# A change to a kernel

A Trainium2 kernel in Tile. Each change is traced through the code before it is run; then its result is given, and at the end why.

## The inputs

From the reference program:

~~~python
D_MODEL = 1024
BATCH = 1
SEQ = 1024
DEPTH = 1
DEC_BATCH = 8
DEC_SEQ = 1
PAST_LEN = 8192
PAGE_SIZE = 128
N_META = 16
D_MIX = D_MODEL
HG_WIDTH = D_MIX // 2
HG_HEAD_DIM = 128
HG_HEADS = HG_WIDTH // HG_HEAD_DIM
HG_CHUNK = 64
SSM_WIDTH = D_MIX - HG_WIDTH
SSM_HEAD_DIM = 64
SSM_HEADS = SSM_WIDTH // SSM_HEAD_DIM
SSM_GROUPS = 2
SSM_STATE = 128
SSM_CHUNK = 128
CONV_WIDTH = 4
CONV_DIM = SSM_WIDTH + 2 * SSM_GROUPS * SSM_STATE
D_FF = 2816
D_IN_PROJ = 4 * HG_WIDTH + SSM_WIDTH + CONV_DIM + SSM_HEADS
SPLITS = (HG_WIDTH, 2 * HG_WIDTH, 3 * HG_WIDTH, 4 * HG_WIDTH,
          4 * HG_WIDTH + SSM_WIDTH, 4 * HG_WIDTH + SSM_WIDTH + CONV_DIM)
EPS = 1e-6
kernel_name = 'hymba_hgrn2_mamba2_macaron_step'
_drawn_inputs = setup_inputs
def setup_inputs(seed: int = 0) -> dict:
    key = jax.random.key(seed)
    ks = jax.random.split(key, 32)
    f32 = jnp.float32
    def nrm(k, shape, scale):
        return scale * jax.random.normal(k, shape, f32)
    L = DEPTH
    dt0 = jnp.exp(jax.random.uniform(ks[20], (L, SSM_HEADS), f32, math.log(1e-3), math.log(1e-1)))
    return {
        'x_prompt': nrm(ks[0], (BATCH, SEQ, D_MODEL), 1.0),
        'x_sample': nrm(ks[1], (DEC_BATCH, DEC_SEQ, D_MODEL), 1.0),
        'state_hgrn': nrm(ks[2], (L, DEC_BATCH, HG_HEADS, HG_HEAD_DIM, HG_HEAD_DIM), 0.3),
        'state_ssm': nrm(ks[3], (L, DEC_BATCH, SSM_HEADS, SSM_HEAD_DIM, SSM_STATE), 0.1),
        'state_conv': nrm(ks[4], (L, DEC_BATCH, CONV_WIDTH - 1, CONV_DIM), 1.0),
        'meta_tokens': nrm(ks[5], (N_META, D_MODEL), 1.0),
        'lb_logits': nrm(ks[6], (L + 1, HG_WIDTH), 0.5),
        'norm_ffn1': 1.0 + nrm(ks[7], (L, D_MODEL), 0.02),
        'w_ffn1_gate': nrm(ks[8], (L, D_MODEL, D_FF), D_MODEL ** -0.5),
        'w_ffn1_up': nrm(ks[9], (L, D_MODEL, D_FF), D_MODEL ** -0.5),
        'w_ffn1_down': nrm(ks[10], (L, D_FF, D_MODEL), D_FF ** -0.5),
        'norm_mix': 1.0 + nrm(ks[11], (L, D_MODEL), 0.02),
        'w_in': nrm(ks[12], (L, D_MODEL, D_IN_PROJ), D_MODEL ** -0.5),
        'hg_norm': 1.0 + nrm(ks[13], (L, HG_WIDTH), 0.02),
        'conv_w': nrm(ks[14], (L, CONV_WIDTH, CONV_DIM), CONV_WIDTH ** -0.5),
        'conv_b': nrm(ks[15], (L, CONV_DIM), 0.01),
        'dt_bias': dt0 + jnp.log(-jnp.expm1(-dt0)),
        'a_log': jnp.log(jax.random.uniform(ks[21], (L, SSM_HEADS), f32, 1.0, 16.0)),
        'd_skip': 1.0 + nrm(ks[16], (L, SSM_HEADS), 0.1),
        'ssm_norm': 1.0 + nrm(ks[17], (L, SSM_WIDTH), 0.02),
        'w_out': nrm(ks[18], (L, D_MIX, D_MODEL), D_MIX ** -0.5),
        'norm_ffn2': 1.0 + nrm(ks[19], (L, D_MODEL), 0.02),
        'w_ffn2_gate': nrm(ks[22], (L, D_MODEL, D_FF), D_MODEL ** -0.5),
        'w_ffn2_up': nrm(ks[23], (L, D_MODEL, D_FF), D_MODEL ** -0.5),
        'w_ffn2_down': nrm(ks[24], (L, D_FF, D_MODEL), D_FF ** -0.5),
        'norm_final': 1.0 + nrm(ks[25], (D_MODEL,), 0.02),
    }
def setup_inputs(seed=0):
    import zlib
    import numpy as np
    out = dict(_drawn_inputs(seed))
    spreads = {}
    factors = {'norm_ffn1': 4.262,
     'hg_norm': 8.0,
     'conv_b': 4.043,
     'ssm_norm': 5.452,
     'norm_ffn2': 8.0,
     'norm_final': 2.804}
    for name, (base, spread) in spreads.items():
        noise = np.random.default_rng([zlib.crc32(name.encode()), seed]).standard_normal(out[name].shape)
        drawn = base * np.exp(spread * noise) if base else spread * noise
        out[name] = __import__('jax').numpy.asarray(drawn.astype(out[name].dtype))
    for name, factor in factors.items():
        out[name] = (out[name] * factor).astype(out[name].dtype)
    return out
~~~

## The kernel

This version passes the check below. Parts that the changes do not touch are left out, as marked.

~~~python
import math
from contextlib import ExitStack
import concourse.bass as bass
import concourse.tile as tile
from concourse import mybir
from concourse.masks import make_identity
from concourse._compat import with_exitstack
F32 = mybir.dt.float32
F32R = mybir.dt.float32r
U8 = mybir.dt.uint8
AF = mybir.ActivationFunctionType
ALU = mybir.AluOpType
PSUM = bass.MemoryType.PSUM
DRAM = bass.MemoryType.DRAM
P = 128
D = 1024
KT = D // P
NM = 16
SEQ = 1024
TP = NM + SEQ
NS = 8
T = TP + NS
DFF = 2816
EPS = 1e-6
Q = T // 4
# ... lines 26 to 36 left out
class Pack:
    def __init__(self, K, tag="s"):
        self.K = K
        self.tag = tag
        self.left = 0
    def tile(self, shape, dt=F32):
        n = 1
        for s in shape[1:]:
            n *= s
        if n > self.left:
            self.cur = self.K.slot(self.tag)
            self.left = SW
        t = self.cur[: shape[0], SW - self.left : SW - self.left + n]
        self.left -= n
        if len(shape) == 3:
            t = t.rearrange("p (a b) -> p a b", a=shape[1])
        elif len(shape) == 4:
            t = t.rearrange("p (a b c) -> p a b c", a=shape[1], b=shape[2])
        return t
class Core:
    def __init__(self, ctx, tc):
        self.nc = tc.nc
        self.tc = tc
        ent = ctx.enter_context
        self.const = ent(tc.tile_pool(name="const", bufs=1))
        self.wsp = ent(tc.tile_pool(name="wsp", bufs=6))
        self.tmp = ent(tc.tile_pool(name="tmp", bufs=2))
        self.sml = ent(tc.tile_pool(name="sml", bufs=2))
        self.mis = ent(tc.tile_pool(name="mis", bufs=4, space=PSUM))
        self.dram = ent(tc.tile_pool(name="dr", bufs=1, space=DRAM))
        self.big = ent(tc.tile_pool(name="big", bufs=1))
        self.n = 0
        self.junk = None
        self.tokens(T)
        self.banks_ = ent(ExitStack())
        self.banks(1)
    def tokens(self, n):
# ... lines 74 to 81 stand in the diff
            self.nc.vector.tensor_copy(c.rearrange("p (a b) -> p a b", a=2), self.ones[1][:, None, :].broadcast_to([P, 2, P]))
            self.junk = c, self.psum()[:, :256]
        c, ps = self.junk
        for _ in range(n):
            self.nc.tensor.matmul(ps, c[:, :P], c, start=True, stop=True)
    def uid(self, s):
        self.n += 1
        return f"{s}_{self.n}"
    def slot(self, tag, w=SW, dt=F32):
        t = self.big.tile([P, SW], dt, tag=tag, name=self.uid(tag), bufs=SLOTS[tag])
        return t[:, :w]
    def t(self, w=CW):
        t = self.tmp.tile([P, 2 * Q], F32, tag="t", name=self.uid("t"), bufs=9)
        return t[:, :w]
# ... lines 96 to 104 stand in the diff
    def psm(self):
        return self.mis.tile([P, 512], F32, tag="mis", name=self.uid("mis"))
    def pack(self, tag="s"):
        return Pack(self, tag)
    def ws(self, dt=F32R):
        return self.wsp.tile([P, 1024], dt, tag="ws", name=self.uid("ws"))
# ... lines 111 to 118 left out
    def split_w(self, raw, t=None):
        t = self.ws() if t is None else t
# ... lines 121 to 126 left out
    def mm3(self, ps, whi, wlo, xhi, xlo, first, last, more=False):
        mm = self.nc.tensor.matmul
        mm(ps, whi, xhi, start=first, stop=False, skip_group_check=more)
        mm(ps, whi, xlo, start=False, stop=False, skip_group_check=more)
        mm(ps, wlo, xhi, start=False, stop=last, skip_group_check=more)
    def rstd(self, out, ps, w, after=None):
        nc = self.nc
        if after is not None:
# ... lines 135 to 142 left out
        def newton():
            nc.vector.scalar_tensor_tensor(q, r, -1.0, r, ALU.mult, ALU.mult)
            nc.vector.scalar_tensor_tensor(q, ps, EPS, q, ALU.add, ALU.mult)
            nc.vector.scalar_tensor_tensor(out, q, 3.0 * 2.0 ** (-2.0 / 3.0), r, ALU.add, ALU.mult)
        return newton
class Rms:
    def __init__(self, K, v, scale):
        self.K, self.v, self.scale = K, v, scale
        self.w = v.shape[1] // 4
    def root(self):
        K, w = self.K, self.w
# ... lines 154 to 170 left out
        K, w = self.K, self.w
# ... lines 172 to 174 left out
class Norm:
    def __init__(self, K, h, spread=None):
        self.K, self.h, self.spread = K, h, spread
        self.rt = {}
        self.sq = {}
        self.newton = {}
# ... lines 181 to 184 left out
    def add(self, k, q):
        K = self.K
        hs = self.h[k][:, q * self.K.Q : q * self.K.Q + self.K.Q]
        if q not in self.sq:
            self.sq[q] = K.t(self.K.Q)
            self.an = K.nc.scalar.activation(self.sq[q], hs, AF.Square)
        else:
            t = K.t(self.K.Q)
            self.an = K.nc.scalar.activation(t, hs, AF.Square)
            K.nc.gpsimd.tensor_add(self.sq[q], self.sq[q], t)
    def begin(self, q, table=True):
        K = self.K
# ... lines 197 to 207 left out
        K = self.K
# ... lines 209 to 223 left out
class Spread:
    def __init__(self, K):
        self.K = K
        self.t = None
    def tile(self):
        if self.t is None:
            self.t = self.K.slot("u", self.K.T)
        return self.t
    def quarter(self, q):
        return self.tile()[:, q * self.K.Q : q * self.K.Q + self.K.Q]
    def lanes(self, n, cs):
        return self.tile().rearrange("p (c n t) -> p n c t", c=2, n=2)[:, n, cs]
def new_x(K):
    K.xhi, K.xlo = ([K.slot("u", T, F32R) for k in range(KT)] for i in range(2))
def plain_x(K, norm, wcol, q):
    cs = slice(q * K.Q, q * K.Q + K.Q)
# ... lines 240 to 248 left out
ORDER = (1, 6, 2, 5, 7, 3, 4)
class Blocks:
    def __init__(self, K, half):
        self.K, self.half = K, half
        self.b, self.op = {}, {}
    def new(self, p):
# ... lines 255 to 263 left out
    def sum_(self, p):
# ... lines 265 to 271 left out
        hi = self.K.slot("u", self.K.T, F32R)
# ... lines 273 to 275 left out
        hi = self.op[p][0]
        lo = self.K.slot("u", self.K.T, F32R)
        self.op[p] = hi, lo
        self.K.nc.vector.tensor_sub(lo, self.src(p), hi.bitcast(F32))
def proj(K, wh, wl, evac, chunks=CHUNKS):
# ... lines 281 to 289 left out
class Fill:
    def __init__(self, K, units):
        self.K = K
        self.units = units
        self.done = set()
        self.jobs, self.period, self.n = [], 1, 0
        self.steps = self.run()
    def run(self):
        K = self.K
        def load(i):
# ... lines 300 to 323 left out
class Steps:
    def __init__(self):
        self.steps = []
        self.at = {}
    def before(self, i, fn):
        self.at.setdefault(max(i, 0), []).append(fn)
    def add(self, mm, post=None):
        self.steps.append((mm, post))
    def also(self, fn):
        mm, post = self.steps[-1]
        self.steps[-1] = (mm, lambda: (post and post(), fn()))
    def run(self):
        for i, (mm, post) in enumerate(self.steps):
            for fn in self.at.pop(i, ()):
                fn()
            mm()
            if post:
                post()
        for i in sorted(self.at):
            for fn in self.at[i]:
                fn()
class Left:
    def __init__(self, K, srcs, n, apart=()):
        self.K, self.n, self.apart = K, n, apart
        self.srcs = dict(zip((1, 7, 4, 2), srcs))
        self.raw, self.w = {}, {}
    def load(self, p):
        self.raw[p] = self.K.raw(self.n * P)
        self.K.nc.sync.dma_start(self.raw[p].rearrange("p (k c) -> p k c", k=self.n), self.srcs[p])
    def sum_(self, p):
        x, y, op = {5: (7, 4, ALU.add), 6: (5, 1, ALU.subtract), 7: (1, 7, ALU.subtract), 3: (2, 6, ALU.subtract)}[p]
        if p not in self.raw:
            self.raw[p] = (self.K.t if p in self.apart else self.K.raw)(self.n * P)
# ... lines 357 to 359 left out
        self.K.nc.scalar.copy(self.w[p][:, : self.n * P], self.raw[p])
    def lo(self, p):
        w, t = self.n * P, self.w[p]
        self.K.nc.vector.tensor_sub(t[:, 512 : 512 + w], self.raw[p], t[:, :w].bitcast(F32))
# ... lines 364 to 377 stand in the diff
        ks = slice(k * K.Q, k * K.Q + K.Q)
# ... lines 379 to 386 stand in the diff
        if (b, cs) not in self.ps:
            K = self.K
            if len(cs) == 2:
                self.ps[b, cs] = K.psum2()[:, :, :self.K.Q]
            else:
                self.ps[b, cs] = (K.psm() if mis and b == 7 else K.psum())[:, None, :self.K.Q]
        return self.ps[b, cs]
    def step(self, S, p, c, cs, mis=False):
        def mm():
# ... lines 396 to 405 stand in the diff
                self.step(S, p, c, (0, 1))
def halves(t):
    return t.rearrange("p (c t) -> p c t", c=2)
def pair(K, S, wg, wu, f, ops, spread, hid, late_r, tight, first=None):
    nc = K.nc
    fs = slice(f * P, f * P + P)
    s0 = len(S.steps)
    tm = {}
    left = Left(K, [wg[:, 0:4, fs], wu[:, 0:4, fs], wu[:, 4:8, fs], wg[:, 4:8, fs]], 4)
    def temp(n, cs):
        if n not in tm:
            tm[n] = halves(K.t(2 * K.Q))
        return tm[n][:, cs]
    def times_r(n, i, cs, src=None):
        t = temp(n, cs)
        nc.vector.tensor_mul(t, t if src is None else src, spread.lanes(i, cs))
        return t
    def post(p, cs, b):
        if p == 1:
            nc.scalar.copy(temp("z", cs), b)
        elif p == 6:
            nc.vector.tensor_add(temp("v", cs), b, temp("z", cs))
        elif p == 2 and f == 0:
            nc.scalar.copy(temp("g0", cs), b)
        elif p == 2:
            t = times_r("g0", 0, cs, b)
            nc.scalar.activation(t, t, AF.Silu)
        elif p == 5:
            nc.vector.tensor_add(temp("x", cs), b, temp("v", cs))
        elif p == 7:
            nc.vector.tensor_add(temp("u1", cs), b, temp("x", cs))
        elif p == 3:
            nc.vector.tensor_add(temp("g1", cs), b, temp("v", cs))
            if f == 0:
                return
            silu(1, cs)
            times_r("u1", 1, cs)
        else:
            nc.vector.tensor_add(temp("u0", cs), b, temp("v", cs))
            if f == 0:
                return
            times_r("u0", 0, cs)
            for n in range(2):
                product_(n, cs)
    def silu(n, cs):
        t = times_r(f"g{n}", n, cs)
        nc.scalar.activation(t, t, AF.Silu)
# ... lines 453 to 459 left out
        Unit(K, left.w, [o.op for o in ops], 4, post).both(S)
        return
    late = {}
# ... lines 463 to 469 left out
    order = first(S, left)
    unit = Unit(K, left.w, [o.op for o in ops], 4, post_first)
# ... lines 472 to 475 left out
    cs = slice(0, 2)
    for i, (fn, *args) in enumerate(((silu, 0, cs), (silu, 1, cs), (times_r, "u0", 0, cs), (product_, 0, cs), (times_r, "u1", 1, cs), (product_, 1, cs))):
        S.before(s0 + late_r + i, lambda fn=fn, args=args: fn(*args))
class Plain:
    def __init__(self, K, w, ops, spread, hid, keep):
        self.K, self.w, self.ops, self.spread, self.hid, self.keep = K, w, ops, spread, hid, keep
        self.g = [None, None]
        self.u = [None, None]
    def place(self, t, n):
        if t[n] is None:
            if t is self.u and self.keep:
                t[n] = halves(self.box()[:, n * 2 * self.K.Q : n * 2 * self.K.Q + 2 * self.K.Q])
            else:
                t[n] = halves(self.K.t(2 * self.K.Q))
        return t[n]
    def box(self):
        if not self.hid:
            self.hid.append(self.K.slot("s", self.K.T))
        return self.hid[0]
    def add(self, S):
        K = self.K
        left = {1: (1, 7, 0), 12: (1, 7, 1), 2: (2, 4, 0), 3: (2, 4, 1)}
        for c, order in enumerate(((1, 2, 12, 3), (1, 12, 2, 3))):
            ps = {}
            for p in order:
                n = left[p][2]
                for i in range(2):
                    def mm(p=p, i=i, n=n, c=c, ps=ps):
                        if p in (1, 12):
                            ps[i, n] = K.psum()[:, : K.Q]
                        product(K, ps[i, n], self.w.w[left[p][i]], self.ops[c].op[p], 4, p in (1, 12), p in (2, 3))
                    def post(i=i, n=n, c=c, ps=ps):
                        if i == 0:
                            K.nc.scalar.copy(self.place(self.g, n)[:, c], ps[i, n])
                        else:
                            K.nc.vector.tensor_copy(self.place(self.u, n)[:, c], ps[i, n])
                    S.add(mm, post if p in (2, 3) else None)
    def late(self, S, at):
        nc = self.K.nc
        cs = slice(0, 2)
        def silu(n):
            g = self.g[n]
            nc.vector.tensor_mul(g, g, self.spread.lanes(n, cs))
            nc.scalar.activation(g, g, AF.Silu)
        def scale(n):
            u = self.u[n]
            nc.vector.tensor_mul(u, u, self.spread.lanes(n, cs))
        def times(n):
            out = halves(self.box()[:, n * 2 * self.K.Q : n * 2 * self.K.Q + 2 * self.K.Q])
# ... lines 525 to 531 stand in the diff
        self.K, self.ops = K, ops
    def jobs(self, S, at):
        K = self.K
        nc = K.nc
        b, hi, lo = {}, {}, {}
# ... lines 537 to 539 left out
        def join(n, a, c):
            b[n] = K.t(w)
            h, l = self.ops[c].op[3]
            nc.vector.tensor_add(b[n], part(h, a).bitcast(F32), part(l, a).bitcast(F32))
        def sub(n, x, y):
            nc.vector.tensor_sub(b[n], b[x], b[y])
# ... lines 546 to 555 left out
        todo = [
            [(join, 5, 0, 0)],
            [(join, 7, 0, 1), (sub, 5, 7, 5)],
            [(cast, 5), (join, 6, 1, 1)],
            [(low, 5), (sub, 7, 6, 7)],
            [(sub, 6, 6, 5), (cast, 7)],
            [(low, 7), (cast, 6)],
            [(low, 6), (join, 4, 1, 0)],
            [(sub, 4, 4, 6), (cast, 4)],
            [(low, 4)],
        ]
        for i, fns in enumerate(todo):
            for fn, *args in fns:
                S.before(at + i, lambda fn=fn, args=args: fn(*args))
    def right(self, m):
        if m in self.op:
            return self.op[m]
        a, c = {1: (0, 0), 2: (1, 0), 3: (1, 1)}[m]
        w = 2 * self.K.Q
        return tuple(t[:, a * w : a * w + w] for t in self.ops[c].op[3])
class Third:
# ... lines 577 to 597 stand in the diff
        h0, h1 = slice(0, 2 * P), slice(2 * P, 4 * P)
        if i == 0:
            self.r = self.K.t(512)
            sub(self.r[:, h0], x[:, h0], y[:, h0])
            add(y[:, h0], y[:, h0], y[:, h1])
        elif i == 1:
            sub(self.r[:, h1], y[:, h0], x[:, h0])
        else:
            sub(x[:, h1], x[:, h1], self.r[:, h1])
    def src(self, i):
        x, y = (l.raw[3] for l in self.lefts)
        return {0: x, 1: self.r, 2: y, 3: x[:, 2 * P :]}[i]
    def hi(self, i):
        src = self.src(i)
# ... lines 612 to 614 left out
        src, t = self.src(i), self.w[i]
        w = src.shape[1]
        self.K.nc.vector.tensor_sub(t[:, 512 : 512 + w], src, t[:, :w].bitcast(F32))
    def mm(self, m):
        K = self.K
        t, o = {1: (0, 0), 2: (0, 256), 7: (1, 0), 6: (1, 256), 5: (2, 0), 4: (2, 256), 3: (3, 0)}[m]
        b = {2: 1, 3: 5, 4: 7}.get(m, m)
        if b not in self.ps:
            self.ps[b] = K.psm()[:, : K.Q]
        x = self.sub.right(m)
        for k in range(2):
            ks = slice(k * K.Q, k * K.Q + K.Q)
            wh, wl = (self.w[t][:, d + o + k * P : d + o + k * P + P] for d in (0, 512))
            K.mm3(self.ps[b], wh, wl, x[0][:, ks], x[1][:, ks], m == b and k == 0, k == 1, m != b)
    def post(self, m):
        K = self.K
        nc, ps = K.nc, self.ps
        if m == 1:
            self.v = halves(K.t(2 * K.Q))
            nc.scalar.copy(self.v[:, 0], ps[1])
        elif m == 6:
            nc.vector.tensor_add(self.v[:, 0], ps[6], self.v[:, 0])
        elif m == 2:
            q = K.slot("s", 4 * K.Q)
            self.q = [halves(q[:, f * 2 * K.Q : f * 2 * K.Q + 2 * K.Q]) for f in range(2)]
            nc.scalar.copy(self.q[0][:, 0], ps[1])
        elif m == 5:
            nc.vector.tensor_add(self.v[:, 1], ps[5], self.v[:, 0])
            nc.vector.tensor_add(self.q[1][:, 1], ps[7], self.v[:, 1])
        elif m == 3:
# ... lines 645 to 710 stand in the diff
class Hidden:
# ... lines 712 to 719 stand in the diff
        def val(p):
            return b[p] if p in b else block({1: 0, 12: 1, 2: 2, 3: 3}[p])
        def sub(p, x, y):
            s = {5: 0, 6: 0, 7: 1, 4: 1}[p]
            if s not in t:
# ... lines 725 to 731 stand in the diff
    def jobs(self, S, i, hid, e0, e1):
        sub, store = self.parts(i, hid)
        ks = (1, 3, 5) if i < FP - 1 else (1, 2, 3)
        for at, args in zip((e0 + 1, *(e1 + k for k in ks)), ((5, 12, 1), (6, 3, 5), (7, 3, 12), (4, 2, 6))):
            S.before(at, lambda args=args: sub(*args))
# ... lines 737 to 753 stand in the diff
        def load(g, c):
            i, n = GROUPS[g]
            op[c][g] = K.slot("u", n * self.K.Q, F32R), K.slot("u", n * self.K.Q, F32R)
            K.nc.sync.dma_start(op[c][g][1].bitcast(F32), self.d[p][:, c, i : i + n].rearrange("p n t -> p (n t)"))
# ... lines 758 to 763 left out
        for (g, c), l, s in zip([(g, c) for g in range(3) for c in range(2)], *at):
            S.before(l, lambda g=g, c=c: load(g, c))
# ... lines 766 to 768 left out
def down(K, S, wdv, hidden, src, h, after):
    nc = K.nc
    s0 = len(S.steps)
    hs = []
    sums, w = {}, {}
# ... lines 774 to 777 left out
    def residual(o, at):
        box = []
        def load():
# ... lines 781 to 783 left out
        S.before(at - 8, load)
        S.before(at, lambda: nc.vector.tensor_add(h[o], h[o], box[0]))
    for o in range(KT):
        residual(o, s0 + 74 + 5 * o)
    def pieces(p, j, g, b, tag, late=0):
        i0, n = GROUPS[g]
        raw = {}
        def load(a):
# ... lines 792 to 794 left out
        def val(x):
            return raw[x] if x in raw else sums[j, g]
        def sum_(x, y, op):
            if p == 5:
                if (j % 2, g) == (0, 0):
                    sums["slots"] = [K.slot("u", 1024) for _ in range(3)]
                sums[j, g] = sums["slots"][g][:, j % 2 * 512 : j % 2 * 512 + n * P]
            nc.vector.tensor_tensor(raw[22] if p == 7 else sums[j, g], val(x), val(y), op)
        def hi():
            src = val({1: 11, 7: 22, 4: 22, 2: 12}.get(p, 0))
            w[p, j, g] = K.ws() if tag is None else K.slot(tag, 1024, F32R)
# ... lines 806 to 811 left out
        for a in {1: (11,), 5: (21, 22), 6: (11,), 7: (22,), 3: (12,), 4: (22,), 2: (12,)}[p]:
            S.before(b - 13, lambda a=a: load(a))
        if p in (5, 6, 7, 3):
            x, y = {5: (21, 22), 6: (0, 11), 7: (22, 0), 3: (12, 0)}[p]
            S.before(b - 9, lambda: sum_(x, y, ALU.add if p == 5 else ALU.subtract))
        S.before(b - 8 + late, hi)
        S.before(b - 7 + late, lo)
    def matmuls(p, j, g, c, op, ps):
        product(K, ps, w[p, j, g], op[c][g], GROUPS[g][1], g == 0, g == 2)
    def post(p, j, cs, b):
        if p == 1:
            tiles(j)
            for i in range(2):
                for n in range(2):
                    nc.scalar.mul(hs[2 * j + i][:, cs, n], b, 0.5)
            return
        for i, n in {5: ((0, 1), (1, 1)), 6: ((0, 1), (1, 0), (1, 1)), 7: ((1, 0), (1, 1)), 3: ((0, 1),), 4: ((1, 0),), 2: ((0, 0),)}[p]:
            t = hs[2 * j + i][:, cs, n]
            nc.vector.scalar_tensor_tensor(t, b, 0.5, t, ALU.mult, ALU.add)
        for i, n in {3: ((0, 1), (1, 1)), 4: ((1, 0),), 2: ((0, 0),)}.get(p, ()):
            if then:
                for c in range(cs.start, cs.stop):
                    then(2 * j + i, 2 * c + n)
    for a, p in enumerate(DORDER):
        b = s0 + 24 * a
        if a == 0:
            at = [b + k for k in (-14, -11, -11, -9, -9, -7)], [b + k for k in (-9, -8, -6, -4, -3, -2)]
        else:
            at = [b - 22 + 3 * m for m in range(6)], [b - 16 + k for k in (0, 3, 6, 9, 11, 13)]
        op = hidden.load(S, p, at)
        if a < 6:
            for j in range(KT // 2):
                box = []
                for g in range(3):
                    pieces(p, j, g, b + 6 * j + 2 * g, None)
                    for c in range(2):
                        def mm(p=p, j=j, g=g, c=c, op=op, box=box):
                            if not box:
                                box.append(K.psum2()[:, :, :K.Q])
                            matmuls(p, j, g, c, op, box[0][:, c])
                        S.add(mm, (lambda p=p, j=j, box=box: post(p, j, slice(0, 2), box[0])) if (g, c) == (2, 1) else None)
        else:
            S.before(b, lambda: K.banks(1))
# ... lines 855 to 858 left out
            for c in range(2):
                for j in range(KT // 2):
                    box = []
                    for g in range(3):
                        def mm(p=p, j=j, g=g, c=c, op=op, box=box):
                            if not box:
                                box.append((K.psum() if c or j else K.psm())[:, :K.Q])
                            matmuls(p, j, g, c, op, box[0])
                        S.add(mm, (lambda p=p, j=j, c=c, box=box: post(p, j, slice(c, c + 1), box[0][:, None])) if g == 2 else None)
def ffn(K, wg, wu, wd, ops, spread, src, first, after, late_r, plain=False):
    NF = DFF // P
    wgv = wg.rearrange("(k p) c -> p k c", p=P)
    wuv = wu.rearrange("(k p) c -> p k c", p=P)
    wdv = wd.rearrange("(f p) c -> p f c", p=P)
    E = mybir.EngineType
    with K.tc.manual_schedule(engines={E.PE, E.DVE, E.Activation, E.SP}):
        S = Steps()
        S.before(32 if plain else 14, lambda: K.banks(2))
        hidden = Hidden(K)
        if plain:
            hid = [[], []]
            lefts = [Left(K, [w[:, k : k + 4, f * P : f * P + P] for w, k in ((wgv, 0), (wuv, 0), (wuv, 4), (wgv, 4))], 4) for f in range(2)]
            first(S, *lefts)
            for f in range(2):
                p = Plain(K, lefts[f], ops, spread, hid[f], f == 1)
                p.add(S)
                p.late(S, late_r + 6 * f)
# ... lines 886 to 902 stand in the diff
    return h
def constants(K, a):
    nc = K.nc
    cst = K.const
    K.ident = cst.tile([P, P], F32, name="ident")
    make_identity(nc, K.ident)
    K.ones = {}
    for n in (1, D):
        K.ones[n] = cst.tile([P, P], F32, name=f"ones{n}")
        nc.vector.memset(K.ones[n], 1.0 / n)
    K.eps = cst.tile([P, 1], F32, name="eps")
    nc.vector.memset(K.eps, EPS)
    K.lna = cst.tile([P, 1], F32, name="lna")
# ... lines 916 to 928 left out
    K.col = K.const.tile([P, n - 8], F32, name="col")
    K.pc = {name: K.col[:, o - 8 : o - 8 + r] for name, (o, r) in off.items()}
# ... lines 931 to 940 left out
    K.st, K.st0 = K.pack(), K.pack("u")
    K.tri = cst.tile([P, P], F32, name="tri")
    nc.gpsimd.affine_select(K.tri, K.ones[1], pattern=[[1, P]], compare_op=ALU.is_ge, fill=0.0, base=0, channel_multiplier=-1)
    K.mid = cst.tile([P, 32], U8, name="mid")
    for r in range(0, P, 32):
        nc.gpsimd.tensor_copy(K.mid[r : r + 32], K.ident[r : r + 32, r : r + 32])
    K.mask = {}
# ... lines 948 to 957 left out
        K.mask[m] = u
# ... lines 959 to 966 left out
    K.lb = cst.tile([P, 4], F32, name="lb")
    K.oml = cst.tile([P, 4], F32, name="oml")
    nc.vector.tensor_mul(K.lb, e[:, 0:4], e[:, 8:12])
    nc.vector.tensor_scalar(K.oml, K.lb, -1.0, 1.0, ALU.mult, ALU.add)
    K.dtb = K.st.tile([P, 8])
    nc.sync.dma_start(K.dtb, a["dt_bias"].to_broadcast([P, 8]))
    K.an = K.st.tile([P, 8])
# ... lines 974 to 976 left out
    K.dcol = K.st.tile([P, 4])
    for hf in range(2):
        nc.sync.dma_start(K.dcol[64 * hf : 64 * hf + 64, :], a["d_skip"].rearrange("l (j f) -> f l j", f=2)[hf].to_broadcast([64, 4]))
    K.sel16 = cst.tile([16, 8], F32, name="sel16")
# ... lines 981 to 984 left out
class Input:
    def __init__(self, K, a, wcol, ops, spread):
        self.K, self.wcol, self.ops, self.spread = K, wcol, ops, spread
        self.a = a
        self.raw = {}
        self.x = {}
        self.tiles = [(2 * Q * c + t0, min(P, 2 * Q - t0)) for c in range(2) for t0 in range(0, 2 * Q, P)]
        self.st = K.sml.tile([P, 3, 10], F32, tag="st0", name="st0", bufs=1)
        K.nc.vector.memset(self.st, 1.0)
        self.d = K.dram.tile([D, T], F32, name="xT")
        self.rest = K.dram.tile([P, KT, 2 * Q - 4 * P], F32, name="xR")
    def load(self, *tiles):
        a = self.a
        parts = [(0, NM, a["meta_tokens"]), (NM, TP, a["x_prompt"][0]), (TP, T, a["x_sample"].rearrange("b s d -> (b s) d"))]
# ... lines 999 to 1005 left out
    def place(self, i):
        K = self.K
# ... lines 1008 to 1014 left out
        def parts(b):
            src = ps[4 * b // m * m].rearrange("p (k t) -> p k t", t=n) if n == P else ps[0][:, : KT * n].rearrange("p (k t) -> p k t", t=n)[:, 4 * b : 4 * b + 4]
            for q in range(4):
                c0, c1 = max(t0, q * Q), min(t0 + n, q * Q + Q)
                if c0 < c1:
                    yield q, slice(c0 - q * Q, c1 - q * Q), src[:, :, c0 - t0 : c1 - t0]
# ... lines 1021 to 1035 left out
        K = self.K
# ... lines 1037 to 1065 left out
        self.K.nc.scalar.activation(self.x[i], self.x[i], AF.Square, accum_out=self.st[:n, 0, i : i + 1])
    def store(self):
        dv = self.d.rearrange("(b k p) t -> b p k t", p=P, b=2)
        for q in range(2):
            for b in range(2):
                self.K.nc.sync.dma_start(dv[b][:, :, q * Q : q * Q + Q], self.raw[b, q])
# ... lines 1072 to 1075 left out
        K = self.K
# ... lines 1077 to 1081 left out
        K = self.K
# ... lines 1083 to 1098 left out
def ssm_project(K, a, o):
# ... lines 1100 to 1123 left out
    K.xs = []
    def unit(k):
# ... lines 1126 to 1147 left out
    proj_first(K, [unit(k) for k in range(3)])
# ... lines 1149 to 1160 left out
def ssm_decay(K, dtT):
# ... lines 1162 to 1167 left out
        return (K.st if name in ("dt", "dta", "cum", "wdec", "ecl") else K.st0).tile([P, 80])
    K.dt = small("dt")
# ... lines 1170 to 1192 left out
    K.da = da
# ... lines 1194 to 1198 left out
    K.cum = small("cum")
# ... lines 1200 to 1202 left out
    last = small("last")
    nc.vector.tensor_copy(last[:, 0:72], pc_[:, 128:200])
    K.wdec = small("wdec")
# ... lines 1206 to 1209 left out
    K.ecl = small("ecl")
# ... lines 1211 to 1215 left out
    K.cumd = K.dram.tile([72, P], F32, name="cumd")
# ... lines 1217 to 1230 left out
        cs = slice(t0, t0 + n)
# ... lines 1232 to 1261 left out
        cs = slice(t0, t0 + n)
# ... lines 1263 to 1270 left out
        py = K.psm()
# ... lines 1272 to 1307 left out
    K.y = xs
# ... lines 1309 to 1381 left out
def ssm_norm(K, g, tag, then):
# ... lines 1383 to 1389 left out
    def spread(i):
        ps, cs = rms.part(i)
# ... lines 1392 to 1398 left out
def hgrn_unit(K, a, hd, x, u, later=None):
# ... lines 1400 to 1408 left out
        nc.scalar.activation(k, src, AF.Sigmoid, scale=-1.0)
# ... lines 1410 to 1428 left out
def hgrn_scan(K, a, o, hd, u, fill, jobs):
# ... lines 1430 to 1432 left out
        return K.sml.tile([r, w], F32, tag=tag, name=K.uid(tag), bufs=1)
# ... lines 1434 to 1450 left out
    for i, src in enumerate((q, f, kg)):
# ... lines 1452 to 1490 left out
    for li, m in enumerate(LEVELS):
# ... lines 1492 to 1509 left out
            def copy(m=m, nb=nb, ps=ps):
                pvm = pd.rearrange("p c (b s i) -> p c b s i", s=2, i=m)[:, :, :, 1]
                nc.vector.copy_predicated(pvm, K.mask[m].rearrange("p (b i) -> p b i", i=m)[:, None].broadcast_to([P, 8, nb, m]), ps[:, :P].rearrange("p (c b i) -> p c b i", c=8, i=m))
                if m == 16:
                    for r in range(0, P, 32):
                        nc.scalar.copy(pv[r : r + 32, :, r : r + 32], pd[r : r + 32])
# ... lines 1516 to 1528 left out
        fn = fp.tile([P, n])
# ... lines 1530 to 1533 left out
        for copy in copies:
# ... lines 1535 to 1603 left out
def hgrn_out(K, hd, pieces, g, tag, then):
# ... lines 1605 to 1607 left out
        cs = slice(c0, c0 + w)
# ... lines 1609 to 1611 left out
    def gate(i):
        ps, cs = rms.part(i)
        nc.vector.tensor_mul(g[:, cs], g[:, cs], ps)
# ... lines 1615 to 1618 left out
def out_proj(K, a, h, part, ops, half, after=None):
# ... lines 1620 to 1638 left out
class Final:
    def __init__(self, K, o, h, nf, t0, bank):
        self.K, self.o, self.h, self.nf, self.t0, self.bank = K, o, h, nf, t0, bank
    def begin(self):
        K = self.K
# ... lines 1644 to 1663 left out
class LastFinal:
    def __init__(self, K, o, h, nf, t0, n):
        self.K, self.o, self.h, self.nf, self.t0, self.n = K, o, h, nf, t0, n
        self.tiles = [(t0 + c, min(P, n - c)) for c in range(0, n, P)]
# ... lines 1668 to 1671 left out
        K = self.K
# ... lines 1673 to 1684 left out
    def second(self):
        K, st = self.K, self.st
        self.ps = [K.psum(), K.psum(), K.psm()]
        junk = K.t(3 * P)
        for j, ps in enumerate(self.ps):
            for c, k in enumerate((4, 5, 7)):
                self.transpose(ps, c, k, j)
        for j, ps in enumerate(self.ps):
            n, yt = self.tiles[j][1], self.yt[j]
            K.nc.scalar.activation(junk[:n], ps[:n, : 3 * P], AF.Square, accum_out=st[:n, 1, j : j + 1])
            for c0, c1, f0 in ((0, 256, 512), (256, 384, 896)):
                K.nc.vector.tensor_mul(yt[:n, f0 : f0 + c1 - c0], ps[:n, c0:c1], self.nf[0][:n, f0 : f0 + c1 - c0])
        K.nc.vector.tensor_add(st[:, 0], st[:, 0], st[:, 1])
        K.nc.vector.tensor_scalar(st[:, 0], st[:, 0], 1.0 / D, EPS, ALU.mult, ALU.add)
    def third(self):
        K = self.K
        nc = K.nc
        v, r, q = (self.st[:, i] for i in (0, 3, 4))
        sums = K.psm()[:, :3]
# ... lines 1704 to 1723 left out
def body(ctx, tc, a, o):
    nc = tc.nc
    K = Core(ctx, tc)
# ... lines 1727 to 1730 left out
    ops = [Blocks(K, i) for i in range(2)]
    spread = Spread(K)
    x = Input(K, a, wn1, ops, spread)
    def before(S, i, *fns):
        for fn in fns:
            S.before(i, (lambda fn=fn: fn[0](*fn[1:])))
# ... lines 1737 to 1848 left out
        hi, lo = K.slot("u", TO, F32R), K.slot("u", TO, F32R)
# ... lines 1850 to 1856 left out
    order = "q0 f0 v0 g0 q1 f1 v1 g1 z0 q2 f2 v2 g2 q3 f3 v3 z1 g3".split()
    raw = ("q0", "f0", "g0", "q1")
    K.y = K.xs[0:4]
    fill = Fill(K, [ssm_gate(K, a, int(n[1])) if n[0] == "z" else hgrn_unit(K, a, int(n[1]), n[0], us[int(n[1])], later if n in raw else None) for n in order])
    kept, opa = [], []
    with K.tc.manual_schedule(engines={mybir.EngineType.PE}):
        ssm_scan(K, a, o, fill)
        fill.until("g0")
        for fn in later[:3]:
# ... lines 1866 to 1895 left out
        for fn in ssm_norm(K, 1, "s", lambda: None):
# ... lines 1897 to 1901 left out
    for fn in hgrn_out(K, 3, pieces, us[3]["g"], "u", lambda: None):
# ... lines 1903 to 1914 left out
        hi, lo = K.slot("u", TO, F32R), K.slot("u", TO, F32R)
# ... lines 1916 to 1983 left out
    def after3(S, h, e3, e0, e1):
# ... lines 1985 to 1989 left out
        for t0, bank, at in (
            (3 * P, K.psm, (e3 + 6, e3 + 8, e3 + 9)),
            (6 * P + 8, K.psm, (e3 + 11, e3 + 13, e3 + 14)),
            (7 * P + 8, K.psm, (e3 + 16, e3 + 18, e3 + 19)),
            (0, K.psm, (e0 + 1, e0 + 2, e0 + 3)),
            (P, K.psum, (e0 + 2, e0 + 3, e0 + 4)),
# ... lines 1996 to 2000 left out
        last = LastFinal(K, o, h, nf, 4 * P, 2 * P + 8)
# ... lines 2002 to 2038 left out
~~~

## The check

Each version is built for the chip and then run in the instruction-level simulator with its race detector on. The run must end, and the outputs must be finite and agree with the reference within bounds. A version can fail by a data race, a semaphore race, a deadlock, NaN or inf, wrong values, a read of memory that it has not written, or a refusal by the build. The simulator fills memory that was never written with NaN and refuses most reads of bytes that still belong to an earlier tile. Tile gives a tile its slot at its first write; tiles of one tag take their slots in the order in which the code first writes them, while other ready work may be reordered; a deadlock over slots is found when the kernel is built.

## Change 1, to the kernel above

~~~diff
--- before.py
+++ after.py
@@ -74,8 +74,9 @@
         self.T, self.Q = n, n // 4
     def banks(self, n):
         self.banks_.close()
-        self.acc = self.banks_.enter_context(self.tc.tile_pool(name="acc", bufs=4 // n, space=PSUM))
+        self.acc = self.banks_.enter_context(self.tc.tile_pool(name="acc", bufs=4 if n == 1 else 1, space=PSUM))
         self.pairs = n == 2
+        self.turn = 0
     def keep_clock(self, n):
         if self.junk is None:
             c = self.ws()[:, :256]
@@ -96,9 +97,13 @@
     def raw(self, w=512):
         t = self.tmp.tile([P, 512], F32, tag="r", name=self.uid("r"), bufs=8)
         return t[:, :w]
-    def psum2(self):
+    def psum2(self, i=None):
         assert self.pairs
-        return self.acc.tile([P, 2, 512], F32, tag="acc", name=self.uid("acc"))
+        if i is None:
+            i, self.turn = self.turn, 1 - self.turn
+        else:
+            self.turn = 1 - i
+        return self.acc.tile([P, 2, 512], F32, tag=f"acc{i}", name=self.uid("acc"))
     def psum(self):
         assert not self.pairs
         return self.acc.tile([P, 512], F32, tag="acc", name=self.uid("acc"))
@@ -364,14 +369,23 @@
     def split(self, p):
         self.hi(p)
         self.lo(p)
-    def plan(self, S, s0, late, sums, order=ORDER, loads=(-11, -11, -10, -10)):
+    def plan(self, S, s0, late, sums):
         for ps, ds, fn in (
-            ((7, 4, 1, 2) if len(order) == 6 else (1, 7, 4, 2), loads, self.load),
+            ((1, 7, 4, 2), (-11, -11, -10, -10), self.load),
             ((5, 6, 7, 3), [d + sums for d in (-7, -7, -6, -5)], self.sum_),
-            (order, [2 * i - 4 + late for i in range(7)], self.hi),
-            (order, [2 * i - 3 + late for i in range(7)], self.lo),
+            (ORDER, [2 * i - 4 + late for i in range(7)], self.hi),
+            (ORDER, [2 * i - 3 + late for i in range(7)], self.lo),
         ):
             for p, d in zip(ps, ds):
+                S.before(s0 + d, lambda p=p, fn=fn: fn(p))
+    def plan_apart(self, S, s0):
+        for fn, at in (
+            (self.load, ((7, -10), (4, -9), (1, -9), (2, -7))),
+            (self.sum_, ((5, -5), (6, -4), (7, -3), (3, -2))),
+            (self.hi, ((1, -4), (6, 0), (2, 2), (5, 4), (7, 6), (4, 10))),
+            (self.lo, ((1, -3), (6, 1), (2, 3), (5, 5), (7, 7), (4, 11))),
+        ):
+            for p, d in at:
                 S.before(s0 + d, lambda p=p, fn=fn: fn(p))
 def product(K, ps, w, op, n, first, last, more=False):
     for k in range(n):
@@ -379,8 +393,8 @@
         wh, wl = (w[:, o + k * P : o + k * P + P] for o in (0, 512))
         K.mm3(ps, wh, wl, op[0][:, ks], op[1][:, ks], first and k == 0, last and k == n - 1, more)
 class Unit:
-    def __init__(self, K, w, ops, n, post, apart=()):
-        self.K, self.w, self.ops, self.n, self.post, self.apart = K, w, ops, n, post, apart
+    def __init__(self, K, w, ops, n, post):
+        self.K, self.w, self.ops, self.n, self.post = K, w, ops, n, post
         self.ps = {}
     def bank(self, p, cs, mis):
         b = {2: 1, 3: 5, 4: 7}.get(p, p)
@@ -396,10 +410,7 @@
             new = p in (1, 6, 5, 7)
             b = self.bank(p, cs, mis)
             product(self.K, b[:, cs.index(c)], self.w[p], self.ops[c][p], self.n, new, True, not new)
-        if p in self.apart:
-            S.add(mm, lambda: self.post(p, slice(c, c + 1), self.bank(p, cs, mis)[:, c : c + 1]))
-        else:
-            S.add(mm, (lambda: self.post(p, slice(cs[0], cs[-1] + 1), self.bank(p, cs, mis))) if c == cs[-1] else None)
+        S.add(mm, (lambda: self.post(p, slice(cs[0], cs[-1] + 1), self.bank(p, cs, mis))) if c == cs[-1] else None)
     def both(self, S):
         for p in ORDER:
             for c in range(2):
@@ -525,7 +536,6 @@
             nc.vector.tensor_mul(out, self.g[n], self.u[n])
         for i, (fn, n) in enumerate(((silu, 0), (silu, 1), (scale, 0), (times, 0), (scale, 1), (times, 1))):
             S.before(at + i, lambda fn=fn, n=n: fn(n))
-ORDER2 = (1, 6, 2, 5, 7, 4)
 SUB = (1, 6, 2, 7, 5, 3, 4)
 class SubBlocks:
     def __init__(self, K, ops):
@@ -577,21 +587,14 @@
     def __init__(self, K, lefts, sub):
         self.K, self.lefts, self.sub = K, lefts, sub
         self.w, self.ps = {}, {}
-    def plan(self, S, s1):
-        for d, fn, *args in (
-            (-2, self.sums, 0),
-            (-1, self.sums, 1),
-            (0, self.hi, 0),
-            (1, self.lo, 0),
-            (1, self.hi, 1),
-            (2, self.lo, 1),
-            (2, self.sums, 2),
-            (3, self.hi, 2),
-            (4, self.lo, 2),
-            (5, self.hi, 3),
-            (6, self.lo, 3),
+    def plan(self, S, s0):
+        for fn, at in (
+            (self.sums, (10, 11, 14)),
+            (self.hi, (11, 12, 14, 16)),
+            (self.lo, (12, 13, 15, 17)),
         ):
-            S.before(s1 + d, lambda fn=fn, args=args: fn(*args))
+            for i, d in enumerate(at):
+                S.before(s0 + d, lambda fn=fn, i=i: fn(i))
     def sums(self, i):
         x, y = (l.raw[3] for l in self.lefts)
         sub, add = self.K.nc.vector.tensor_sub, self.K.nc.vector.tensor_add
@@ -645,66 +648,89 @@
             nc.vector.tensor_add(self.q[0][:, 1], ps[5], self.v[:, 0])
         elif m == 4:
             nc.vector.tensor_add(self.q[1][:, 0], ps[7], self.v[:, 0])
-def two_pairs(K, S, wg, wu, i, ops, spread, hids, sub):
+def two_pairs(K, S, wg, wu, i, ops, spread, hids, sub, before):
     nc = K.nc
-    cs = slice(0, 2)
-    s0 = len(S.steps)
-    s1 = s0 + 2 * len(ORDER2)
+    s0 = len(S.steps) - (0 if before else 2)
     tm = [{}, {}]
     lefts = []
     for n in range(2):
         fs = slice((2 * i + n) * P, (2 * i + n) * P + P)
         lefts.append(Left(K, [wg[:, 0:4, fs], wu[:, 0:4, fs], wu[:, 4:8, fs], wg[:, 4:8, fs]], 4, (3,) if n == 0 else ()))
-        lefts[n].plan(S, (s0, s1)[n], 0, 0, ORDER2, (-11, -10, -10, -9))
+        lefts[n].plan_apart(S, s0 + 12 * n)
     third = Third(K, lefts, sub)
-    third.plan(S, s1)
+    third.plan(S, s0)
+    banks = [{}, {}]
+    def bank(f, p, c):
+        d = banks[f]
+        if p in (7, 4):
+            if c not in d:
+                d[c] = K.psm()[:, : K.Q]
+            return d[c]
+        n = {1: "a", 2: "a", 6: "b", 5: "c"}[p]
+        if n not in d:
+            d[n] = K.psum2(0 if n == "a" else 1)[:, :, : K.Q]
+        return d[n] if c is None else d[n][:, c]
     def temp(f, n):
         if n not in tm[f]:
             tm[f][n] = halves(K.t(2 * K.Q))
         return tm[f][n]
-    def gate(f, n, t, src):
-        nc.vector.tensor_mul(t, src, spread.lanes(n, cs))
+    def times_r(n, t, src=None):
+        nc.vector.tensor_mul(t, t if src is None else src, spread.lanes(n, slice(0, 2)))
+    def silu(t):
         nc.scalar.activation(t, t, AF.Silu)
-    def out(f, n, u):
-        nc.vector.tensor_mul(u, u, spread.lanes(n, cs))
+    def out(f, n):
         if not hids[f]:
             hids[f].append(K.slot("s", K.T))
-        nc.vector.tensor_mul(halves(hids[f][0][:, n * 2 * K.Q : n * 2 * K.Q + 2 * K.Q]), temp(f, f"g{n}"), u)
-    def post(f, p, c, b):
+        nc.vector.tensor_mul(halves(hids[f][0][:, n * 2 * K.Q : n * 2 * K.Q + 2 * K.Q]), temp(f, f"g{n}"), temp(f, ("v", "u1")[n]))
+    def post(f, p, c):
         if p == 1:
-            nc.scalar.copy(temp(f, "v"), b)
+            nc.scalar.copy(temp(f, "v"), bank(f, p, None))
         elif p == 6:
-            nc.vector.tensor_add(temp(f, "v"), b, temp(f, "v"))
+            nc.vector.tensor_add(temp(f, "v"), bank(f, p, None), temp(f, "v"))
         elif p == 2:
-            gate(f, 0, temp(f, "g0"), b)
+            times_r(0, temp(f, "g0"), bank(f, p, None))
+            silu(temp(f, "g0"))
         elif p == 5:
-            nc.vector.tensor_add(temp(f, "g1"), b, temp(f, "v"))
+            nc.vector.tensor_add(temp(f, "g1"), bank(f, p, None), temp(f, "v"))
         elif p == 7:
-            nc.vector.tensor_add(temp(f, "u1")[:, c], b, temp(f, "g1")[:, c])
+            nc.vector.tensor_add(temp(f, "u1")[:, c], bank(f, p, c), temp(f, "g1")[:, c])
         elif p == 4:
-            u = temp(f, "v")
-            nc.vector.tensor_add(u, b, u)
-            out(f, 0, u)
-    def second(f):
-        g = temp(f, "g1")
-        nc.vector.tensor_add(g, g, third.q[f])
-        gate(f, 1, g, g)
-    def third_step(m):
-        third.mm(m)
-        third.post(m)
+            nc.vector.tensor_add(temp(f, "v")[:, c], bank(f, p, c), temp(f, "v")[:, c])
+    def steps(f, p):
+        for c in range(2):
+            def mm(c=c):
+                new = p in (1, 6, 5, 7)
+                product(K, bank(f, p, c), lefts[f].w[p], ops[c].op[p], 4, new, True, not new)
+            S.add(mm, (lambda c=c: post(f, p, c)) if c == 1 or p in (7, 4) else None)
+            j = len(S.steps) - 1 - s0 - 14
+            if 0 <= j < len(SUB):
+                S.also(lambda j=j: (third.mm(SUB[j]), third.post(SUB[j])))
     for f in range(2):
-        unit = Unit(K, lefts[f].w, [o.op for o in ops], 4, lambda p, c, b, f=f: post(f, p, c, b), (7,))
-        for p in ORDER2:
-            for c in range(2):
-                j = len(S.steps) - s1
-                unit.step(S, p, c, (0, 1))
-                if 3 <= j < 10:
-                    S.also(lambda m=SUB[j - 3]: third_step(m))
-    S.before(s1 + 10, lambda: second(0))
-    S.before(s1 + 11, lambda: out(0, 1, temp(0, "u1")))
-    S.before(s1 + 12, lambda: second(1))
-    S.before(s1 + 13, lambda: out(1, 1, temp(1, "u1")))
-    return s1
+        steps(f, 1)
+        if f == 0 and before:
+            before()
+        elif f == 1:
+            steps(0, 4)
+        for p in (6, 2, 5, 7):
+            steps(f, p)
+    def g1(f):
+        nc.vector.tensor_add(temp(f, "g1"), third.q[f], temp(f, "g1"))
+    for d, fn, *args in (
+        (16, lambda: times_r(0, temp(0, "v"))),
+        (17, out, 0, 0),
+        (22, g1, 0),
+        (23, lambda: (times_r(1, temp(0, "g1")), silu(temp(0, "g1")))),
+        (24, lambda: times_r(1, temp(0, "u1"))),
+        (25, out, 0, 1),
+        (26, g1, 1),
+        (28, lambda: (times_r(1, temp(1, "g1")), silu(temp(1, "g1")))),
+        (28, lambda: times_r(0, temp(1, "v"))),
+        (29, out, 1, 0),
+        (30, lambda: times_r(1, temp(1, "u1"))),
+        (31, out, 1, 1),
+    ):
+        S.before(s0 + d, lambda fn=fn, args=args: fn(*args))
+    return s0, lambda: steps(1, 4)
 FP = DFF // P // 2
 DORDER = (1, 5, 6, 7, 3, 4, 2)
 GROUPS = [(0, 4), (4, 4), (8, 3)]
@@ -712,8 +738,9 @@
     def __init__(self, K):
         self.K = K
         self.d = {p: K.dram.tile([P, 2, FP, self.K.Q], F32, name=K.uid("hd")) for p in ORDER}
-    def parts(self, i, hid):
+    def parts(self, i, hid, apart=False):
         K = self.K
+        engine = K.nc.gpsimd if apart else K.nc.vector
         t, b = {}, {}
         def block(n):
             return hid[n // 2][0][:, n % 2 * 2 * self.K.Q : n % 2 * 2 * self.K.Q + 2 * self.K.Q]
@@ -725,7 +752,7 @@
                 t[s] = K.slot("s", self.K.T)
             o = (p in (6, 4)) * 2 * self.K.Q
             b[p] = t[s][:, o : o + 2 * self.K.Q]
-            K.nc.vector.tensor_sub(b[p], val(x), val(y))
+            engine.tensor_sub(b[p], val(x), val(y))
         def store(p):
             K.nc.sync.dma_start(self.d[p][:, :, i, :], halves(val(p)))
         return sub, store
@@ -737,17 +764,12 @@
             S.before(at + 2, lambda p=args[0]: store(p))
         for at, p in ((e0 + 2, 1), (e1 + 1, 3), (e1 + 2, 2)):
             S.before(at, lambda p=p: store(p))
-    def jobs_apart(self, S, i, hid, s1):
-        n = s1 + 12
-        last = i == FP - 1
-        sums = (0, 2, 3, 4) if last else (0, 2, 4, 6)
-        stores = (2, 3, 4, 4, 5, 6) if last else (4, 5, 6, 7, 8, 9)
-        sub, store = self.parts(i, hid)
-        for d, args in zip(sums, ((5, 12, 1), (6, 3, 5), (7, 3, 12), (4, 2, 6))):
-            S.before(n + d, lambda args=args: sub(*args))
-        S.before(s1 + 2, lambda: store(1))
-        for d, p in zip(stores, (5, 3, 6, 2, 7, 4)):
-            S.before(n + d, lambda p=p: store(p))
+    def jobs_apart(self, S, i, hid, s0):
+        sub, store = self.parts(i, hid, True)
+        for d, args in zip((26, 32, 33, 34), ((5, 12, 1), (6, 3, 5), (7, 3, 12), (4, 2, 6))):
+            S.before(s0 + d, lambda args=args: sub(*args))
+        for d, p in zip((18, 29, 32, 33, 35, 36, 38), (1, 5, 3, 2, 6, 7, 4)):
+            S.before(s0 + d, lambda p=p: store(p))
     def load(self, S, p, at):
         K = self.K
         op = [{}, {}]
@@ -886,17 +908,20 @@
             hidden.jobs(S, 0, hid, late_r + 6, late_r + 12)
         sub = SubBlocks(K, ops)
         sub.jobs(S, late_r + 14)
+        before = None
         for i in range(int(plain), NF // 2):
             hid, e = [], []
             if i > int(plain):
                 hid = [[], []]
-                hidden.jobs_apart(S, i, hid, two_pairs(K, S, wgv, wuv, i, ops, spread, hid, sub))
+                s0, before = two_pairs(K, S, wgv, wuv, i, ops, spread, hid, sub, before)
+                hidden.jobs_apart(S, i, hid, s0)
                 continue
             for f in (2 * i, 2 * i + 1):
                 hid.append([])
                 pair(K, S, wgv, wuv, f, ops, spread, hid[-1], late_r, f == (2 if plain else 1), first if f == 0 else None)
                 e.append(len(S.steps))
             hidden.jobs(S, i, hid, *([late_r + 6, max(late_r + 7, e[1])] if i == 0 else e))
+        before()
         h = []
         down(K, S, wdv, hidden, src, h, after)
         S.run()
~~~

### Trace

1. Hunks in order.
- `banks`: pool `acc` in pair mode gets `bufs=1`; `self.turn = 0`.
- `psum2(i)`: tags `acc0`, `acc1`, one two-bank slot each.
- `Left.plan` loses its `order` and `loads` arguments; `plan_apart` is new (tags `r`, `t`, `ws`).
- `Unit` loses `apart`; `ORDER2` goes.
- `Third.plan`: offsets are now from `s0`.
- `two_pairs`: own `bank`; products 7 and 4 move to tag `mis`; product 4 is deferred into the next block.
- `Hidden.parts`, `jobs_apart`: `sub` on GpSimd, new offsets.
- `ffn`: carries `before`.

2. PSUM space. `acc0` 2 banks + `acc1` 2 + `mis` 4 = 8, the number of banks. `self.turn` is set in `banks(1)` inside `__init__`. Callers without `i` alternate tags, and a tile waits for the release of the previous tile of its tag.

3. Step layout relative to `s0`, with `before` set: 0,1 f0p1; 2,3 previous f1p4; 4,5 p6; 6,7 p2; 8,9 p5; 10,11 p7; 12,13 f1p1; 14,15 f0p4; 16,17 p6; 18,19 p2; 20,21 p5; 22,23 p7. The next `s0` is 24 later. In the first call `s0 = len - 2`, so f0p1 sits at 2,3 and p6 at 4 as usual; `hi(1)` at -4 only comes earlier. `SUB` runs after steps 14 to 20 in order 1,6,2,7,5,3,4. Does the deferred `steps(1, 4)` at relative 26,27 trigger a third step? There `j` = 12, 13, beyond `len(SUB)` = 7, so it adds none.

4. `acc` lifetimes. "a" on `acc0`: written at 0,1, read by post 1, accumulated at 6,7, released by post 2 at step 7; f1's "a" is written at 12. "b" on `acc1`: 4,5, released at 5; "c": 8,9, released at 9; f1: 16,17 and 20,21. Each tag holds one tile at a time. `start=True` on half 1 clears only its own bank, since `[P, 2, 512]` puts each half in a separate bank.

5. `mis` count, 4 slots. f0's p7 banks A0 (step 10) and A1 (11) live until post 4 at steps 14 and 15. Step 14: mm p4 c0, post releases A0, then `ps[1]` is allocated (A1, ps1). Step 15: A1 released, `ps[6]` allocated and released by its post. Step 16: `ps[1]` released by the copy into `q[0][:, 0]`. Step 17: `ps[7]`; 18: `ps[5]`; 19 releases `ps[5]`; 20 releases `ps[7]`. B0, B1 come at 22, 23 and are released at 26, 27. At most three are live. After the last pair `before()` runs at relative 24,25, so both are free before `down`.

6. Weights against use. `hi`/`lo` at p1 -4/-3 (use 0), p6 0/1 (4), p2 2/3 (6), p5 4/5 (8), p7 6/7 (10), p4 10/11 (14); for f1 add 12, with p4 written at 22/23 and used at 26. Third: `w[0]` 11/12, used at 14 and 16; `w[1]` 12/13, used at 15 and 17; `w[2]` 14/15, used at 18 and 20; `w[3]` 16/17, used at 19. Each is written before its use.

7. Tag `ws`, 6 slots. Lifetimes: f1p1 8–13, f0p7 6–11, f0p4 10–15, T0 11–16, f1p6 12–17, T1 12–17, f1p2 14–19, T2 14–20, f1p5 16–21, T3 16–19.
- At 12: f1p1, f0p4, T0, f1p6, T1 = 5.
- At 14: f1p1 is gone; f0p4, T0, f1p6, T1, f1p2, T2 = 6.
- At 16: f0p4 is gone; T0, f1p6, T1, f1p2, T2, f1p5 = 6, and `hi(3)` needs a seventh.
Does that deadlock? The earliest release is T0, after `third.mm(2)` at step 16 (index 2 of `SUB`, `t = 0`). On PE that needs step 16's product (f1p6, ready) and `acc1`, freed at 9; `ps[1]` already exists. Neither needs Activation work traced after the hi: post 1 of the third, the copy reading `ps[1]`, was traced at 14. So the stalled hi is released. Step 17: `lo` of T3 on DVE waits for that hi, which is released without DVE work of step 17. At 18 f1p7 is added while f1p6 and T1 went at 17: f1p2, T2, f1p5, T3, f1p7 = 5. This is a stall and not a cycle. Whether `keep_clock`'s junk tile still holds a `ws` slot depends on left-out callers.

8. Tag `t`, 9 slots, 2·Q wide. f0: raw3 (-2 to 17), v (1–17), g0 (7–17), g1 (9–25), u1 (10–25), `third.r` (10–13), `third.v` (14–20). f1: v (13–29), g0 (19–31), g1 (21–31), u1 (22–31).
- At 14: raw3, v, g0, g1, u1, v', third.v = 7.
- At 22: g1, u1, v', g0', g1', u1', next raw3 = 7.
- At 25 the next v is allocated after `out(0, 1)` releases two.
The count stays under 9. The `SubBlocks` tiles overlap the first pairs by the left-out `late_r`.

9. Tag `r`, 8 slots. Per left: loads 7, 4, 1, 2 and sums 5, 6, plus 3 for n=1. f0's raws live until: 1 at -3, 6 at 1, 2 at 3, 5 at 5, 7 at 7, 4 at 11. f1's loads come at 2, 3, 3, 5. At 3: f0 {2,5,7,4} + f1 {7,4,1} = 7. At 5: {5,7,4} + 4 = 7. At 7: {7,4} + 4 + raw5' = 7. At 8: {4} + 6 = 7. At 10: {4} + {7,4,2,5,6,3} = 7. f1's raw3 lives to 15; next loads at 14, 15, 15, 17. At 15: {7,4,2,5,3} + 3 = 8, with raw2' and raw3' released by `lo` at 15. That fits.

10. In-place hazards. Sum order 5, 6, 7, 3 is kept: `7 = 1 - 7` comes after 5 read raw7. `third.sums(0)` at 10 reads f1's raw3, written by `sum_` 3 at 12-2 = 10. `plan_apart` registers before `third.plan`, so the write is traced first. `sums(2)` at 14 precedes `hi(3)` at 16; `hi(0)`/`lo(0)` at 11/12 come earlier, and `hi(2)` follows `sums(2)` at 14 in list order.

11. Values. Post 4 now adds half by half into v; post 5 read v earlier (9 and 21). `times_r(0, v)` at 16 follows step 15; for f1 at 28 it follows 27. `g1(0)` at 22 follows post 7 of f0 and the last `q` write at 20. `g1(1)` at 26 follows post 7 at 23, which needs g1 without q. `silu` is applied after `q` and the lane factor, and u1 is scaled at 24 and 30 before `out`. The formulas match the removed `gate`, `second` and `out`.

12. Hidden jobs. Blocks are written at 17, 25, 29, 31. `store(1)` at 18; `sub 5` at 26 reads blocks 1 and 0; sub 6, 7, 4 at 32–34; stores follow their writers. GpSimd operands are SBUF slots of tag `s`, which is legal. Last pair: `down` starts at `s0 + 26`, and DORDER loads p1 from `b-14` = relative 12 to `b-7` = 19. Group 2 covers i = 8..10, with loads at `b-9` = 17 and `b-7` = 19, while `store(1)` for i = 10 is at 18. The list `(-14, -11, -11, -9, -9, -7)` zips with (g,c) = (0,0),(0,1),(1,0),(1,1),(2,0),(2,1). So `load(2, 0)` is at `b-9` = `s0+17`.

13. That load reads `self.d[1][:, 0, 8:11]`, including index 10. In the old layout `b = s1+12`, so the load was at `s1+3`, after `store(1)` at `s1+2`. In the new one the load at 17 is traced before the store at 18. Tile sees a write after a read, and slice 10 of `d[1]` has never been written when the DMA reads it. If the last call has `before` set, which holds since it is not the first call, `s0 + 24` ends the pair and `before()` adds 2 steps, confirming `b = s0+26`. Group 1 (i = 4..7) is long stored. Product 5 loads at `b+24-22+12` = 40, after its store at 29.

14. Weighing. The slot counts close, with `ws` tightest. The early read of unwritten DRAM in `d[1]` is certain on every schedule. It is either refused as an unwritten read or it carries the NaN fill into `split` and the outputs. The forecast is the unwritten read, with NaN in the output next.

Verdict before the run: it reads memory that it has not written, or goes out of bounds (chance of passing: 8 in 100).

### Result

The version produced NaN or inf.

~~~text
NonfiniteError: hd_2_109 has 33536 nan elements, 33.33333333333333%
~~~

## Trying a fix

Step 13 found it: `load(2, 0)` at 17 precedes `store(1)` at 18. With `Q` = 262, the message's 33536 is 128 · 262, one block of three in group 2, matching unwritten index 10. `hd_2_109` is likely `d[1]`. The store must come first.

~~~diff
--- before.py
+++ after.py
@@ -769,5 +769,5 @@
         for d, args in zip((26, 32, 33, 34), ((5, 12, 1), (6, 3, 5), (7, 3, 12), (4, 2, 6))):
             S.before(s0 + d, lambda args=args: sub(*args))
-        for d, p in zip((18, 29, 32, 33, 35, 36, 38), (1, 5, 3, 2, 6, 7, 4)):
+        for d, p in zip((17, 29, 32, 33, 35, 36, 38), (1, 5, 3, 2, 6, 7, 4)):
             S.before(s0 + d, lambda p=p: store(p))
     def load(self, S, p, at):
~~~

At 17 the list order is `out(0, 0)` from `two_pairs`, `store(1)` from `jobs_apart`, then `load(2, 0)` from `down`, so index 10 is written before it is read. Other products load later than their stores. No tile or slot is added. The store makes SP wait for `out` one step earlier, with no visible cycle. The remaining risk is a race or wrong value that the NaN hid. Chance of passing: 86 in 100.

The patched version passed the check.

The run confirms that storing product 1 at 17 removes the NaN; it was not run on a chip. The patch cures the fault and keeps the rest of the change; it gives up one step of delay for that store. "Other products load later than their stores" is too wide: product 5's first load, at 28, precedes its store at 29, but reads group 0. The group 2 load, at 40, follows it.

## Why change 1 failed

The rule comes from the code: `Steps.run` traces jobs by index, and jobs of one index in the order in which they were registered, so the last pair's store must be traced before the load that needs it. The unchanged `at` line was safe before the change because `store(1)` at `s1 + 2` preceded the load at `s1 + 3`.

A chip would be harmed too: the load precedes the store and would feed old DRAM contents to the matmul (not run).

The trace in hindsight. Steps 12 and 13 decided it, and both hold. Step 8 has two false lifetimes: f1's `g0` is last read by `out, 1, 0` at 29, not at 31, and `third.r` is last read by `sums(2)` at 14, not at 13. Neither changes the slot counts or the verdict.

Step 14 left open whether the read would be refused or would carry the NaN fill, and ranked refusal first. The run settles it: NaN, reported in the DRAM tensor itself and not in an output. Its mention of `split` rested on left-out lines.

Step 7 assumed that the allocation in `Third.hi`, which is left out, takes `ws`, and left `keep_clock`'s slot open. Step 8 left the `SubBlocks` overlap open. The patched version keeps those schedules and passes, so neither deadlocks.

To carry over. When a change moves step offsets or defers steps across a loop's end, recompute the index of each DRAM store of the last trip against the earliest load of that slice in the next phase, even where the load's line is unchanged.
